# A change to a kernel

A Trainium2 kernel in raw Bass. Each change is traced through the code before it is run; then its result is given, and at the end why.

## The inputs

From the reference program:

~~~python
D_MODEL = 1024
BATCH = 1
SEQ = 1024
DEPTH = 2
DEC_BATCH = 8
DEC_SEQ = 1
PAST_LEN = 4096
PAGE_SIZE = 128
N_MIXERS = 2
N_CONV_LAYERS = (DEPTH + 1) // 2
N_ATTN_LAYERS = DEPTH // 2
CONV_WIDTH = 3
N_HEADS = 8
QK_NOPE_DIM = 128
QK_ROPE_DIM = 64
V_HEAD_DIM = 128
Q_LORA_RANK = 384
KV_LORA_RANK = 256
D_FF = 2816
ROPE_THETA = 10000.0
RMS_EPS = 1e-6
Q_BLOCK = 128
N_MOD = 6
ATTN_SCALE = (QK_NOPE_DIM + QK_ROPE_DIM) ** -0.5
kernel_name = 'hybrid_shortconv_mla_convffn_step'
~~~

The reference program's inputs, by name, type and shape:

~~~text
x_prompt: float32 [1, 1024, 1024]
x_sample: float32 [8, 1, 1024]
cache_kv_latent: float32 [1, 320, 128, 256]
cache_k_rope: float32 [1, 320, 128, 64]
state_mixconv: float32 [1, 8, 2, 1024]
state_ffnconv: float32 [2, 8, 2, 2816]
page_table: int32 [8, 32]
c_prompt: float32 [1, 1024]
c_sample: float32 [8, 1024]
mod_w: float32 [2, 1024, 6144]
mod_b: float32 [2, 6144]
norm_mix_pre: float32 [2, 1024]
norm_mix_post: float32 [2, 1024]
norm_ffn_pre: float32 [2, 1024]
norm_ffn_post: float32 [2, 1024]
sc_w_in: float32 [1, 1024, 3072]
sc_conv_w: float32 [1, 3, 1024]
sc_w_out: float32 [1, 1024, 1024]
mla_w_qa: float32 [1, 1024, 384]
mla_qa_norm: float32 [1, 384]
mla_w_qb: float32 [1, 384, 1536]
mla_w_kva: float32 [1, 1024, 320]
mla_kv_norm: float32 [1, 256]
mla_w_kvb: float32 [1, 256, 2048]
mla_w_o: float32 [1, 1024, 1024]
ffn_w_in: float32 [2, 1024, 5632]
ffn_conv_w: float32 [2, 3, 2816]
ffn_conv_b: float32 [2, 2816]
ffn_w_out: float32 [2, 2816, 1024]
~~~

## The kernel

This version passes the check below. Parts that the changes do not touch are left out, as marked.

~~~python
from contextlib import ExitStack, contextmanager
import numpy as np
import concourse.bass as bass
from concourse import mybir
F32 = mybir.dt.float32
F32R = mybir.dt.float32r
BF16 = mybir.dt.bfloat16
I32 = mybir.dt.int32
ALU = mybir.AluOpType
ACT = mybir.ActivationFunctionType
AX = mybir.AxisListType
P = 128
D = 1024
KD = D // P
TP = 1024
NS = 8
T = TP + NS
KT_TOK = TP // P
F = 2816
KF = F // P
UC, NU = T // 3, 3
PL = TP - (NU - 1) * UC
RB = UC // 4
H = 8
DN, DR, DV = 128, 64, 128
# ... lines 26 to 30 left out
EPS = 1e-6
SCALE = float(DN + DR) ** -0.5
NEG = -1e30
# ... lines 34 to 40 stand in the diff
    def __init__(self, slot, done, before, kt, loads):
        self.slot, self.done, self.before, self.kt, self.loads = slot, done, before, kt, loads
def block_plan():
    last, loads = [0] * 9, [0] * 9
    blocks, first = [], {}
    def add(stage, slots, kts, dmas=None):
        first[stage] = len(blocks)
        for n, (s, kt) in enumerate(zip(slots, kts)):
            loads[s] += 16 * (dmas[n] if dmas else 1)
            blocks.append(Block(s, len(blocks) + 1, last[s], kt, loads[s]))
            last[s] = len(blocks)
    resident = [5, 6, 7, 8, 0, 1, 2, 3]
    after = [4, 5] + [n % 5 for n in range(2 * KF - 2 + NU * KD * len(PARTS22))]
# ... lines 54 to 63 left out
class Tally:
    def __init__(self, n=0):
        self.n, self.loops = n, []
    def __call__(self, more=0):
        value = self.n + more
        for i, per in self.loops:
            value = i * per + value
        return value
    def add(self, k=1):
        self.n += k
def wait(eng, sem, value):
    if isinstance(value, int) and value <= 0:
        return
    eng.wait_ge(sem, value)
@contextmanager
def loop(eng, trips, per):
    entry = {t: t.n for t in per}
    with eng.Fori(0, trips) as i:
        for t, k in per.items():
            t.loops.append((i, k))
        yield i
    for t, k in per.items():
        assert t.n - entry[t] == k, (t.n - entry[t], k)
        t.n += (trips - 1) * k
        t.loops.pop()
def build(nc, ins, outs):
# ... lines 90 to 98 left out
        at = room[0]
# ... lines 100 to 102 left out
    def at(name, shape, off, dt=F32):
        assert name not in names
        names.add(name)
        return nc.alloc_sbuf_tensor_at(name, shape, dt, offset=off, align_bytes=8)
    T4, U4 = T * 4, UC * 4
    WB = KD * P * 4
    A_H = arena(2 * KD * T4)
    A_U = arena(38528)
    A_W = arena(4 * 2 * WB)
    A_A = arena(2 * KF * U4)
    A_C = arena(11136)
    A_S = arena(2752)
    assert room[0] <= nc.sbuf_usable_end, (room[0], nc.sbuf_usable_end)
    A_M, A_MW, A_MA = A_U, A_U + KD * T4, A_U + KD * T4 + 9 * WB
    xT = at("xT", [P, KD, T], A_U)
# ... lines 118 to 133 left out
    off = A_U + 2 * KD * U4 + 2 * WB
# ... lines 135 to 138 left out
    def small(name, shape, dt=F32):
        n = int(np.prod(shape[1:])) * (2 if dt == BF16 else 4)
        off = c0[0]
        c0[0] += (n + 31) // 32 * 32
        assert c0[0] <= A_S, name
        return at(name, shape, off, dt)
    modv = small("modv", [P, 2 * MODS * KD, MLANES])
    vec = small("vec", [P, 4, P])
    ident = small("ident", [P, P])
# ... lines 148 to 150 left out
    prev_mix = small("prev_mix", [P, KD, NS])
    prev_ffn = small("prev_ffn", [P, 2, KF, NS])
    sqx = [small("sqx0", [P, UC]), at("sqx1", [P, UC], A_S)]
    ss_x = at("ss_x", [P, UC], A_S + U4)
    tmp_s = small("tmp_s", [P, KD, NS])
    root_t = small("root_t", [P, 3, 4 * NU])
# ... lines 157 to 187 stand in the diff
    qn_hi = at("qn_hi", [P, KQ, T], A_M + KQ * T4, F32R)
    sqm = [at(f"sqm{i}", [P, T], A_M + (2 * KQ + i) * T4) for i in range(2)]
    kvbV = at("kvbV", [P, KC, H, DV], A_M + 2 * KQ * T4)
    kno = at("kno", [P, H, TP], A_M)
    v_sb = at("v_sb", [P, H, KT_TOK, DV], A_H)
    qno = at("qno", [P, H, T], A_H + KT_TOK * D * 4)
    assert KT_TOK * D * 4 + H * T4 <= 2 * KD * T4
    wn_hi = at("wn_hi", [P, KQ, H, DN], A_MW, F32R)
    off = slots_at[1]
# ... lines 197 to 203 left out
    off = A_MW
# ... lines 205 to 216 left out
    off = A_A + KQ * H * (DN + DR) * 4
    assert A_A - A_MA + KQ * H * (DN + DR) * 4 + 3 * T4 <= H * T4
    rsm = at("rsm", [P, T], off)
    off = A_MA
# ... lines 221 to 230 left out
    off = A_S
# ... lines 232 to 250 left out
    off = A_MW + KC * KTB + KTB // 2
# ... lines 252 to 255 left out
    off = kT_at[1] + KC * KTB + KTB // 2
# ... lines 257 to 263 left out
    off = (off + 31) // 32 * 32
# ... lines 265 to 267 left out
    with ExitStack() as ctx:
        ps = ctx.enter_context(nc.psum_tensor("ps", [P, 8, 512], F32))
        def bank(b):
            return ps[:, b, :]
        def upset(s):
            return ps[:, 3 * s:3 * s + NU, 0:UC]
        rs, stat_b = ps[:, 2, 0:UC], ps[0:RB, 2, UC:UC + 4]
        def chunked(ap):
            return ap.rearrange("p (c n) -> p c n", c=NU)
        def sem(name):
# ... lines 278 to 289 stand in the diff
        a_e, mul_done, conv_done, act_done = sem("a_e"), sem("mul_done"), sem("conv_done"), sem("act_done")
        g_ready, g_out = sem("g_ready"), [sem("g_out0"), sem("g_out1")]
# ... lines 292 to 295 left out
        so_added, sx_ready, sx_added = sem("so_added"), sem("sx_ready"), sem("sx_added")
        stat_ready, var_ready, root_ready = sem("stat_ready"), sem("var_ready"), sem("root_ready")
        inv_ready, rs_ready, invm_ready, rsm_ready = sem("inv_ready"), sem("rs_ready"), sem("invm_ready"), sem("rsm_ready")
        xc_in, t_done, x_new, x_out = sem("xc_in"), sem("t_done"), sem("x_new"), sem("x_out")
        u_ready, hh_ready, h_ready = sem("u_ready"), sem("hh_ready"), sem("h_ready")
# ... lines 301 to 341 left out
        def up_cols(c):
            return slice(c * UC, (c + 1) * UC)
        def ring(j):
            return bank(3 + j % 5)
        def kt_part(m, j):
# ... lines 347 to 352 stand in the diff
        AL0 = {"so": 0, "d0": 2, "op": 8, "d1": 11}
        def parts_of(d):
# ... lines 355 to 407 left out
        def _(sp):
            def load(n, src):
                k = blocks[n]
                wait(sp, w_done, k.before)
# ... lines 412 to 419 stand in the diff
            vrows(0, 123, kv_norm.rearrange("l (m p) -> (l m) p", p=P))
            for n, v in enumerate((n_mix_pre, n_mix_post, n_ffn_pre, n_ffn_post)):
                vrows(1, 16 * n, v.rearrange("l (m p) -> (l m) p", p=P))
            vrows(1, 64, ffn_conv_b.rearrange("l (m p) -> (l m) p", p=P))
            for l in range(2):
# ... lines 425 to 441 stand in the diff
                if d % 2 == 0:
                    for m in range(KD):
                        load(n + m, src[:, :, m * P:(m + 1) * P])
# ... lines 445 to 450 left out
            def load_ffn(l):
                n = first[f"f{l}"]
                for f in range(KF):
# ... lines 454 to 456 left out
            for f in range(KD):
# ... lines 458 to 466 stand in the diff
            for m in range(KC):
                load(n1 + m, block_cols(w_kva, m * P))
            src = w_kva.rearrange("(k p) m -> p k m", p=P)
            k = blocks[n1 + 2]
            wait(sp, w_done, k.before)
# ... lines 472 to 475 left out
            sp.wait_ge(h_ready, 3 * NU)
            sp.dma_start(wq_raw[:].rearrange("p k h n -> p k (h n)"), w_qb.rearrange("(k p) m -> p k m", p=P)
                         ).then_inc(wq_in, 16)
            for g in range(2):
                sp.dma_start(tabC[g * DR:(g + 1) * DR, :], rope_tab[0:DR, :]).then_inc(tab_in, 16)
                sp.dma_start(tabS[g * DR:g * DR + DR // 2, :], rope_tab[DR + DR // 2:P, :]).then_inc(tab_in, 16)
                sp.dma_start(tabS[g * DR + DR // 2:(g + 1) * DR, :], rope_tab[DR:DR + DR // 2, :]).then_inc(tab_in, 16)
# ... lines 483 to 485 left out
            sp.wait_ge(qn_r, NU)
# ... lines 487 to 508 left out
        def _(pool):
# ... lines 510 to 554 left out
            def down_moves(d):
# ... lines 556 to 566 left out
                pool.wait_ge(h_ready, NU * (d + 1) + 1)
# ... lines 568 to 572 left out
                store_x(d, 1)
# ... lines 574 to 580 stand in the diff
            load_act(0, 0)
            load_act(0, 1)
            store_tail(D, mix_p, mix_s[:, 1, :], 2)
# ... lines 584 to 637 left out
            for c in range(NU):
                for t0, n in y_tiles(c):
                    pool.wait_ge(yt_ea, yt + 1)
                    pool.wait_ge(yt_ed, yt + 1)
                    dst = y_sample if t0 == PL and c == NU - 1 else y_prompt[c * UC + t0:c * UC + t0 + n, :]
# ... lines 643 to 653 left out
            pool.wait_ge(state_out, 16 * 3)
# ... lines 655 to 657 left out
        def _(act):
            split = [0]
            def hi_to(n):
                while split[0] <= min(n, len(blocks) - 1):
                    k = blocks[split[0]]
                    act.wait_ge(raw_ready[k.slot], k.loads)
                    act.activation(w_hi[k.slot][:, 0:k.kt, :], w_raw[k.slot][:, 0:k.kt, :], ACT.Copy
                                   ).then_inc(hi_ready, 1)
                    split[0] += 1
# ... lines 667 to 692 stand in the diff
            def square_x(j, m, src, tiles):
                wait(act, x_new, KD * j + m + 1 - KD * NU if j >= NU else 0)
                wait(act, sx_added, 7 * j + max(1, m - 2) if m >= 2 else 7 * j - 1 + m)
                act.activation(tiles[m % 2][:], src[:, m, :], ACT.Square).then_inc(sx_ready, 1)
            def h_round(j, m, u, b):
                c = j % NU
                act.wait_ge(u_ready, KD * j + m + 1)
                if m == 0 and c == NU - 1:
                    act.activation(h_hi[:, :, TP:T], u[:, :, PL:UC], ACT.Copy)
                n = UC if c < NU - 1 else PL
                act.activation(h_hi[:, m, c * UC:c * UC + n], u[:, m, 0:n], ACT.Identity, bias=b[:, m, 0:1]
# ... lines 704 to 717 stand in the diff
                v, n = o_ready(d, c, m)
                act.wait_ge(v, n)
                i = KD * c + m
                if i == 0 and d != 2:
                    stage = ("sc", "f0", None, "f1")[d]
                    act.wait_ge(tail_out, 32 * (d + 1 if d < 2 else 3))
                    for u in range(2):
                        act.wait_ge(g_out[u], 8 * (UP0[stage] + (KF if d else KD)))
# ... lines 726 to 728 left out
                wait(act, so_added, k + max(1, m - 2) if m >= 2 else k - 1 + m)
# ... lines 730 to 732 left out
            def act_hi_group(d, i):
                c, k0, k1 = groups_of(d)[i]
                g = AL0[DOWN[d]] + i
                hi, _, raw = act_at(d, c, k0, k1)
# ... lines 737 to 740 left out
            def down8(d):
# ... lines 742 to 744 left out
                B = mod(l, 3)
# ... lines 746 to 790 left out
            def down22(d):
# ... lines 792 to 795 left out
                B = mod(1, 0)
# ... lines 797 to 842 left out
            def gate_hi(stage, f, dst):
                act.wait_ge(g_ready, UP0[stage] + f + 1)
                act.activation(dst[:, f, :], g_sb[f % 2][:, 0:UC], ACT.Copy).then_inc(gh_ready, 1)
            def conv_in(stage, f, n, parity):
                k = blocks[n]
                act.wait_ge(w_done, k.done)
                wait(act, conv_done, UP0[stage] + f)
                act.activation(chunked(a_sb[:, 2:2 + T]), upset(parity), ACT.Copy).then_inc(a_e, 1)
            hi_to(2)
            for f in range(KD):
                b = first["sc"] + 3 * f
                hi_to(b + 4)
                if f == 0:
# ... lines 856 to 863 stand in the diff
                act.preload_act_table(ACT.Silu)
                stage, n0 = f"f{l}", first[f"f{l}"]
                for f in range(KF):
                    b = n0 + 2 * f
                    hi_to(b + 3)
# ... lines 869 to 878 left out
            def square_root_m(n, k):
                act.wait_ge(varm_ready, n)
                act.activation(t_root[:, 0:k], t_var[:, 0:k], ACT.Sqrt).then_inc(rootm_ready, 1)
# ... lines 882 to 937 left out
            def vk_out(j, dst):
                act.wait_ge(vk_mm, j + 1)
                src = ring(j) if len(dst.shape) == 2 else ring(j).rearrange("p (h n) -> p h n", n=DV)
# ... lines 941 to 1022 left out
            act.activation(ovs[:], bank(0)[:, 0:H * NS].rearrange("p (h b) -> p h b", h=H), ACT.Copy).then_inc(ov_e, 1)
# ... lines 1024 to 1027 left out
        def _(dve):
            steps = Tally()
            split = [0]
            def step(ins):
                ins.then_inc(dve_step, 1)
                steps.add()
            def settle():
                dve.wait_ge(dve_step, steps())
            def lo_to(n):
                while split[0] <= min(n, len(blocks) - 1):
                    k = blocks[split[0]]
                    dve.wait_ge(hi_ready, k.done)
                    dve.tensor_tensor(w_lo[k.slot][:, 0:k.kt, :], w_raw[k.slot][:, 0:k.kt, :],
                                      w_hi[k.slot][:, 0:k.kt, :].bitcast(F32), ALU.subtract
                                      ).then_inc(w_ready, 1)
# ... lines 1043 to 1090 stand in the diff
                step(dve.tensor_tensor(w, dst, v, ALU.mult))
# ... lines 1092 to 1098 stand in the diff
                dve.wait_ge(root_ready, q)
                newton(4, inv_ready)
            def rs_in(q):
                dve.wait_ge(rs_ready, q)
            def add_squares(n, m, dst, tiles, sem_):
                wait(dve, sem_, n + m - 1)
                dve.tensor_tensor(dst[:], (tiles[0] if m == 1 else dst)[:], tiles[m % 2][:], ALU.add).then_inc(sem_, 1)
            def add_x(j, m, tiles):
                dve.wait_ge(sx_ready, KD * j + m + 1)
                add_squares(7 * j, m, ss_x, tiles, sx_added)
            def add_o(d, c, m):
# ... lines 1110 to 1128 stand in the diff
            def h_low(j, u, B, ms):
                c = j % NU
                n = UC if c < NU - 1 else PL
                for m in ms:
# ... lines 1133 to 1138 left out
                    if m == KD - 1:
                        ins.then_inc(h_ready, 1)
# ... lines 1141 to 1149 left out
            def scale_tiles(d, c, G, ms):
                n = UC if c < NU - 1 else PL
                t = 24 * d + KD * c
                for m in ms:
                    dve.scalar_tensor_tensor(o_sb[:, m, 0:n], o_sb[:, m, 0:n], G[:, m, 0:1], rs[:, 0:n],
                                             ALU.mult, ALU.mult).then_inc(t_done, 1)
                dve.wait_ge(xc_in, 16 * (NU * d + c + 1))
# ... lines 1157 to 1169 stand in the diff
            def act_lo_group(d, i):
                c, k0, k1 = groups_of(d)[i]
# ... lines 1172 to 1178 left out
            def down8(d, kt, t0):
                b, l, j0 = first[DOWN[d]], d // 2, NU * (d + 1)
                G, A, B = mod(l, 2), mod(l, 4), mod(l, 3)
# ... lines 1182 to 1236 left out
            def down22(d, t0):
# ... lines 1238 to 1240 left out
                G, A, B = mod(l, 5), mod(1, 1), mod(1, 0)
# ... lines 1242 to 1315 left out
            def gate(stage, f, n, parity):
                k = blocks[n]
                dve.wait_ge(w_done, k.done)
                wait(dve, g_out[f % 2], 8 * UP0[stage] + 16 * (f // 2))
                dve.tensor_tensor(chunked(g_sb[f % 2][:]), chunked(y_sb[:]), upset(parity), ALU.mult).then_inc(g_ready, 1)
# ... lines 1321 to 1324 left out
            def conv_start(h):
                dve.wait_ge(h_ready, h)
# ... lines 1327 to 1331 left out
            for f in range(KD):
                b = first["sc"] + 3 * f
                if f:
                    gate("sc", f - 1, b - 1, 1 - f % 2)
# ... lines 1336 to 1341 stand in the diff
                dve.tensor_tensor(chunked(a_sb[:, 2:2 + T]), chunked(a_sb[:, 2:2 + T]), upset(1 - f % 2), ALU.mult
                                  ).then_inc(mul_done, 1)
                lo_to(b + 5)
# ... lines 1345 to 1350 stand in the diff
            dve.sem_inc(tail_ready, 1)
            gate_low("sc", KD - 1, act8_hi, act8_lo)
            down8(0, KD, 0)
            def up(l):
                stage, n0 = f"f{l}", first[f"f{l}"]
                conv_start(NU * (2 * l + 2))
                for f in range(KF):
                    b = n0 + 2 * f
                    if f:
                        dve.wait_ge(act_done, l * KF + f)
# ... lines 1361 to 1367 left out
                dve.wait_ge(act_done, l * KF + KF)
                gate(stage, KF - 1, first[f"d{l}"] - 1, 1)
                dve.wait_ge(g_ready, UP0[stage] + KF)
# ... lines 1371 to 1542 left out
            dve.sem_inc(cmb_dve, 1)
# ... lines 1544 to 1549 left out
            dve.sem_inc(cmb_dve, 1)
# ... lines 1551 to 1557 left out
        def _(pe):
# ... lines 1559 to 1626 stand in the diff
                                    skip_group_check=True)
                return ins
            def spread(out, k0):
                for t in range(4):
# ... lines 1631 to 1636 stand in the diff
                token_sums(stat_b, ss_x).then_inc(stat_ready, 1)
            def stat_o(q, d, c):
                pe.wait_ge(so_added, 7 * (NU * d + c + 1))
                wait(pe, var_ready, q - 1)
                token_sums(stat_b, ss_o).then_inc(stat_ready, 1)
            def spread_x(q, d, c):
                pe.wait_ge(inv_ready, q)
                pe.wait_ge(t_done, 24 * d + KD * (c + 1))
                spread(rs, 0).then_inc(rs_ready, 1)
            def spread_o(q, d, c):
                pe.wait_ge(inv_ready, q)
                if d < 3 or c == 0:
                    pe.wait_ge(u_ready, KD * (NU * (d + 1) + c))
                else:
                    pe.wait_ge(t_done, 24 * d + KD * c)
# ... lines 1652 to 1662 stand in the diff
                    pe.matmul(o, w_hi[k.slot][:, t, :], h_hi[:, t, up_cols(c)], start=t == 0, stop=False)
                    pe.matmul(o, w_hi[k.slot][:, t, :], h_lo[:, t, up_cols(c)], start=False, stop=False)
                    ins = pe.matmul(o, w_lo[k.slot][:, t, :], h_hi[:, t, up_cols(c)], start=False, stop=t == KD - 1)
# ... lines 1666 to 1675 left out
            def out_tile(d, c, m, between):
# ... lines 1677 to 1681 left out
                for n, (k0, k1) in enumerate(parts):
# ... lines 1683 to 1691 left out
                    hi, lo, _ = act_at(d, c, k0, k1)
# ... lines 1693 to 1747 left out
            def ahead(d, a, v):
                h = NU * (d + 1)
                pe.wait_ge(h_ready, h + 2)
                wait(pe, o_e, 24 * d + 16 + 4)
# ... lines 1752 to 1757 left out
                pe.wait_ge(h_ready, h + 3)
# ... lines 1759 to 1761 left out
            for c in range(NU):
# ... lines 1763 to 1778 stand in the diff
                ahead(2 * l, b, b + 1)
                for f in range(1, KF):
# ... lines 1781 to 1790 left out
            def spread_m(n):
# ... lines 1792 to 1795 left out
                else:
                    pe.wait_ge(lat_r, 1)
                    wait(pe, qn_t, n - 3)
# ... lines 1799 to 1913 left out
            def scores(n):
# ... lines 1915 to 1922 left out
                for b in range(i // 4 + 1):
# ... lines 1924 to 1926 left out
                    if b == i // 4:
                        pe.matmul(out[:, k1 - P:k1], ident_b[:], mask_b[:], start=False, stop=False,
                                  skip_group_check=True)
# ... lines 1930 to 1977 left out
            def decode_scores(m):
# ... lines 1979 to 1984 left out
                for k in range(KC):
                    for g in range(4):
                        pe.matmul(rows(g), qlat[:, k, b, :], kT[z][k][:, g * 512:(g + 1) * 512], start=k == 0, stop=False,
                                  skip_group_check=True)
# ... lines 1989 to 2036 left out
            for k in range(KC):
                o = bank(3)[:, k * NS * H:(k + 1) * NS * H]
                pe.matmul(o, lat_row[:, k * P:(k + 1) * P], e_diag[:].rearrange("p b h -> p (b h)"), start=True, stop=False,
                          skip_group_check=True)
# ... lines 2041 to 2063 left out
def rope_table():
    half = DR // 2
# ... lines 2066 to 2070 left out
def kernel(**inputs):
# ... lines 2072 to 2074 left out
    arrays, ins, outs = {}, [], []
    for name in _INS:
# ... lines 2077 to 2082 left out
        ins.append(nc.dram_tensor(f"in_{name}", a.shape, mybir.dt.from_np(a.dtype), kind="ExternalInput").ap())
    arrays["in_rope"] = rope_table()
    ins.append(nc.dram_tensor("in_rope", (P, T), F32, kind="ExternalInput").ap())
    for name, shape in _OUTS:
        outs.append(nc.dram_tensor(f"out_{name}", shape, F32, kind="ExternalOutput").ap())
# ... lines 2088 to 2090 left out
~~~

## The check

Each version is built for the chip and then run in the instruction-level simulator with its race detector on. The run must end, and the outputs must be finite and agree with the reference within bounds. A version can fail by a data race, a semaphore race, a deadlock, NaN or inf, wrong values, a read of memory that it has not written, or a refusal by the build. The simulator fills memory that was never written with NaN and refuses most reads of bytes that still belong to an earlier tile. The race detector takes semaphore waits and drains, with what follows from them, as order. Queue order serves between TensorE's matmuls and transposes, except in the row-tile case below; on another engine it does not order a compute instruction's write after an earlier compute instruction's read, whatever the distance. It also counts as data races, when nothing orders them, two engines on one PSUM bank and 32-partition quadrant, reads included; two matmuls from different row tiles of one tiling mode into one bank and quadrant; and two Pool instructions in which different Q7 cores both read or both write the same 16 partitions, the cores being counted from each operand's start partition. A wait on an engine's compute instruction covers its earlier compute instructions. Most reads of SBUF or PSUM bytes last written under another tensor's name are refused, padding included.

## Change 1, to the kernel above

~~~diff
--- before.py
+++ after.py
@@ -34,7 +34,8 @@
 TAIL = 2 + NS
 MODS = 6
 MLANES = 1 + NS
-MB = 512
+MH = 3 * D
+MG = MH // 8
 PARTS8 = [(0, 8)]
 PARTS22 = [(0, 8), (8, 16), (16, 22)]
 class Block:
@@ -157,31 +158,35 @@
     t_var, t_root, t_inv = root_t[0:RB, 0, :], root_t[0:RB, 1, :], root_t[0:RB, 2, :]
     rows16 = small("rows16", [P, 2 * NS], I32)
     part8 = small("part8", [P, 1], I32)
+    csT = small("csT", [P, KD, MLANES])
     VA, VB = vec[:, 0, :], vec[:, 1, :]
     v_modb, v_scw, v_qan, v_kvn = VA[:, 0:96], VA[:, 96:120], VA[:, 120:123], VA[:, 123:125]
     v_norm = VB[:, 0:64]
     v_cb = VB[:, 64:108]
     x_in = at("x_in", [P, KT_TOK, D], A_H)
-    mod_raw = [at(f"mod_raw{b}", [P, KD, MB], A_H + KT_TOK * D * 4 + b * KD * MB * 4) for b in range(2)]
-    off = A_A
+    mod_raw = [at(f"mod_raw{b}", [P, MH], o + i * MH * 4)
+               for b, (o, i) in enumerate(((A_W, 0), (A_W, 1), (A_H + KT_TOK * D * 4, 0), (A_H + KT_TOK * D * 4, 1)))]
+    mod_late = [at(f"mod_late{b}", [P, MH], A_A + 2 * KD * U4 + b * MH * 4) for b in range(3)]
+    u8 = at("u8", [P, KD, UC], A_A)
+    sqs = [at(f"sqs{i}", [P, UC], A_A + KD * U4 + i * U4) for i in range(2)]
+    off = A_A + KD * U4 + 2 * U4
     xs_in = at("xs_in", [NS, D], off); off += D * 4
     c_in = at("c_in", [MLANES, D], off); off += D * 4
     packs = at("packs", [P, 4, P], off); off += 4 * P * 4
     mix_in = at("mix_in", [2 * NS, D], off); off += D * 4
     ffn_in = at("ffn_in", [2 * NS, 2, F], off); off += 2 * F * 4
     csil = at("csil", [MLANES, D], off); off += D * 4
-    csT = at("csT", [P, KD, MLANES], off); off += 512
     ptmp = at("ptmp", [P, KF, NS], off); off += 1024
-    mrow = [at(f"mrow{i}", [MLANES, MB], off + i * MB * 4) for i in range(2)]; off += 2 * MB * 4
+    mrow = [at("mrow0", [P, 2, MG], off)]; off += 2 * MG * 4
     assert off <= A_A + 2 * KF * U4
-    u8 = at("u8", [P, KD, UC], A_A)
-    sqs = [at(f"sqs{i}", [P, UC], A_A + KD * U4 + i * U4) for i in range(2)]
     off = A_U
     a_sb = at("a_sb", [P, 2 + T], off); off += (2 + T) * 4 + 24
     y_sb = at("y_sb", [P, T], off); off += T4
     g_sb = [at(f"g_sb{i}", [P, T], off + i * T4) for i in range(2)]; off += 2 * T4
     tail = at("tail", [P, KF, TAIL], off); off += KF * TAIL * 4 + 16
     tail_t = at("tail_t", [TAIL, F], A_U)
+    off = (off + 31) // 32 * 32
+    mrow.append(at("mrow1", [P, 2, MG], off)); off += 2 * MG * 4
     assert off <= slots_at[4] and F * 4 <= 3 * T4
     q_raw = at("q_raw", [P, KQ, T], A_M)
     qn_lo = at("qn_lo", [P, KQ, T], A_M, F32R)
@@ -278,12 +283,12 @@
             return ctx.enter_context(nc.semaphore(name))
         const_ready = sem("const_ready")
         vec_in, c_loaded, mix_loaded, ffn_loaded = sem("vec_in"), sem("c_loaded"), sem("mix_loaded"), sem("ffn_loaded")
-        x_loaded, xs_loaded, state_out = sem("x_loaded"), sem("xs_loaded"), sem("state_out")
+        x_loaded, xs_loaded, state_out = [sem("x_loaded0"), sem("x_loaded1")], sem("xs_loaded"), sem("state_out")
         csil_ready = sem("csil_ready")
         setup_t, setup_e = sem("setup_t"), sem("setup_e")
-        xt_t, xt_e = sem("xt_t"), sem("xt_e")
-        mod_loaded = [sem("mod_loaded0"), sem("mod_loaded1")]
-        mod_mm, mrow_e = sem("mod_mm"), sem("mrow_e")
+        xt_t, xt_ea, xt_ed = sem("xt_t"), sem("xt_ea"), sem("xt_ed")
+        mod_loaded = [sem(f"mod_loaded{b}") for b in range(4)]
+        mod_mm, mod_ea, mod_ed = sem("mod_mm"), sem("mod_ea"), sem("mod_ed")
         mod_t, mod_done = sem("mod_t"), sem("mod_done")
         raw_ready = [sem(f"raw_ready{i}") for i in range(9)]
         hi_ready, w_ready, w_done = sem("hi_ready"), sem("w_ready"), sem("w_done")
@@ -347,6 +352,21 @@
             if j < 8:
                 return kT[m % 2][j // 4][:, (j % 4) * 512:(j % 4 + 1) * 512]
             return kTr[m % 2][:, (j - 8) * 512:(j - 7) * 512]
+        def mod_tile(j):
+            if j < KD:
+                return mod_raw[j % 4], j % 4, 16 * (j // 4 + 1)
+            b = (j - KD) % 3
+            return mod_late[b], b, 32 + 16 * ((j - KD) // 3 + 1)
+        def mod_src(j):
+            h, k = j // KD, j % KD
+            return mod_w[h // 2][k * P:(k + 1) * P, h % 2 * MH:(h % 2 + 1) * MH]
+        MOD_STEPS = {p: (KD + 2 * i, KD + 2 * i + 1) for i, p in enumerate((1, 2, 3, 4, 6, 7, 8, 9, 11, 12, 13, 14))}
+        MOD_PART = {j: p for p, js in MOD_STEPS.items() for j in js}
+        MOD_TURN = {5: 1, 10: 2, 15: 3}
+        def modg(h, b):
+            return modv[:, h * 24 + 12 * b:h * 24 + 12 * (b + 1), :].rearrange("p (g i) c -> p i g c", g=4)
+        def modb(h, b):
+            return v_modb[:, h * 24 + 12 * b:h * 24 + 12 * (b + 1)].rearrange("p (g i) -> p i g", g=4)
         blocks, first = block_plan()
         UP0 = {"sc": 0, "f0": KD, "f1": KD + KF}
         DOWN = ["so", "d0", "op", "d1"]
@@ -412,8 +432,23 @@
                 sp.dma_start(w_raw[k.slot][:, 0:k.kt, :], src).then_inc(raw_ready[k.slot], 16)
             def vrows(t, r0, src):
                 sp.dma_start(packs[r0:r0 + src.shape[0], t, :], src).then_inc(vec_in, 16)
+            def load_mod(j):
+                dst, b, _ = mod_tile(j)
+                if KD <= j < KD + 3:
+                    sp.wait_ge(setup_e, 3)
+                if j >= KD + 3:
+                    sp.wait_ge(mod_mm, j - 2)
+                elif 4 <= j < KD:
+                    sp.wait_ge(mod_mm, j - 3)
+                sp.dma_start(dst[:], mod_src(j)).then_inc(mod_loaded[b], 16)
             sp.dma_start(c_in[0:1, :], c_prompt).then_inc(c_loaded, 16)
             sp.dma_start(c_in[1:MLANES, :], c_sample).then_inc(c_loaded, 16)
+            for z in range(2):
+                sp.dma_start(x_in[:, 4 * z:4 * z + 4, :], x_prompt[512 * z:512 * z + 512, :].rearrange("(t p) d -> p t d", p=P)
+                             ).then_inc(x_loaded[z], 16)
+            sp.dma_start(xs_in[:], x_sample).then_inc(xs_loaded, 16)
+            for j in range(4):
+                load_mod(j)
             vrows(0, 0, mod_b.rearrange("l (m p) -> (l m) p", p=P))
             vrows(0, 96, sc_conv_w.rearrange("k (m p) -> (k m) p", p=P))
             vrows(0, 120, qa_norm.rearrange("l (m p) -> (l m) p", p=P))
@@ -425,17 +460,9 @@
                 vrows(2 + l, 0, ffn_conv_w[l].rearrange("k (m p) -> (k m) p", p=P))
             sp.dma_start(mix_in[:], state_mix.rearrange("b k d -> (b k) d")).then_inc(mix_loaded, 16)
             sp.dma_start(ffn_in[:], state_ffn.rearrange("l b k d -> (b k) l d")).then_inc(ffn_loaded, 16)
-            sp.dma_start(x_in[:], x_prompt.rearrange("(t p) d -> p t d", p=P)).then_inc(x_loaded, 16)
-            sp.dma_start(xs_in[:], x_sample).then_inc(xs_loaded, 16)
-            mods = Tally(1)
-            for l in range(2):
-                with loop(sp, MODS, {mods: 2}) as i:
-                    for b in range(2):
-                        c = sp.snap(i * (2 * MB) + b * MB)
-                        sp.wait_ge(mod_mm, mods())
-                        mods.add()
-                        sp.dma_start(mod_raw[b][:], mod_w[l][:, bass.ds(c, MB)].rearrange("(k p) m -> p k m", p=P)
-                                     ).then_inc(mod_loaded[b], 16)
+            for j in range(4, KD):
+                load_mod(j)
+            sp.wait_ge(mod_mm, 6)
             def load_down(d, w):
                 src = w.rearrange("(k p) m -> p k m", p=P)
                 n = first[DOWN[d]]
@@ -458,9 +485,15 @@
                 for u, c in enumerate((D, 2 * D, 0)):
                     n = 3 * f + u
                     if n == 4:
+                        for j in range(KD, KD + 3):
+                            load_mod(j)
                         sp.wait_ge(h_ready, NU)
                         sp.wait_ge(x_saved, 16 * NU)
                     load(n, block_cols(sc_w_in, c + f * P))
+                    for j in range(KD + 3, 4 * KD):
+                        if MOD_PART[j - 3] + 5 == n:
+                            load_mod(j)
+            sp.wait_ge(mod_mm, 4 * KD)
             load_down(0, sc_w_out)
             load_ffn(0)
             n1 = first["m1"]
@@ -574,7 +607,8 @@
                 pool.wait_ge(h_ready, NU * (d + 1) + 2)
                 load_x(d, 2)
                 store_x(d, 2)
-            pool.wait_ge(xt_e, 2 * (KT_TOK + 1))
+            pool.wait_ge(xt_ea, KT_TOK + 1)
+            pool.wait_ge(xt_ed, KT_TOK + 1)
             for c in range(NU):
                 pool.dma_start(x_d[c], xT[:, :, up_cols(c)]).then_inc(x_saved, 16)
             store_g("sc", KD)
@@ -667,26 +701,14 @@
             act.preload_act_table(ACT.Silu)
             act.wait_ge(c_loaded, 32)
             act.activation(csil[:], c_in[:], ACT.Silu).then_inc(csil_ready, 1)
-            n = 0
             for t in range(KT_TOK + 1):
                 w = P if t < KT_TOK else NS
-                for half in range(2):
-                    act.wait_ge(xt_t, n + 1)
-                    act.activation(xT[:, 4 * half:4 * half + 4, t * P:t * P + w],
-                                   bank(5 + n % 3).rearrange("p (k t) -> p k t", k=4)[:, :, 0:w], ACT.Copy
-                                   ).then_inc(xt_e, 1)
-                    n += 1
-            mms, turned = Tally(2), Tally(-2)
-            def mod_evac():
-                for b in range(2):
-                    act.wait_ge(mod_mm, mms(1))
-                    wait(act, mod_t, turned(1))
-                    mms.add()
-                    turned.add()
-                    act.activation(mrow[b][:], bank(b)[0:MLANES, :], ACT.Copy).then_inc(mrow_e, 1)
-            mod_evac()
-            with loop(act, 2 * MODS - 1, {mms: 2, turned: 2}):
-                mod_evac()
+                act.wait_ge(xt_t, 2 * t + 1)
+                act.activation(xT[:, 0:4, t * P:t * P + w], bank(3 + 2 * t % 3).rearrange("p (k t) -> p k t", k=4)[:, :, 0:w],
+                               ACT.Copy).then_inc(xt_ea, 1)
+            def mod_evac(h):
+                act.wait_ge(mod_mm, KD * (h + 1))
+                act.activation(mrow[h > 0][:, 0, :], bank(6)[:, 0:MG], ACT.Copy).then_inc(mod_ea, 1)
             def root(q):
                 act.wait_ge(var_ready, q)
                 act.activation(t_root[:, 0:4], t_var[:, 0:4], ACT.Sqrt).then_inc(root_ready, 1)
@@ -704,14 +726,17 @@
                                ).then_inc(hh_ready, 1)
             def mod(l, kind):
                 return modv[:, (l * MODS + kind) * KD:(l * MODS + kind + 1) * KD, :]
-            act.wait_ge(xt_e, 2 * (KT_TOK + 1))
             act.preload_act_table(ACT.Sqrt)
+            act.wait_ge(xt_ea, KT_TOK + 1)
+            act.wait_ge(xt_ed, KT_TOK + 1)
             for c in range(NU):
                 for m in range(KD):
                     square_x(c, m, xT[:, :, up_cols(c)], sqs)
-                root(c + 1)
-                if c == 0:
-                    hi_to(1)
+            act.wait_ge(var_ready, NU)
+            act.activation(t_root, t_var, ACT.Sqrt).then_inc(root_ready, NU)
+            mod_evac(0)
+            hi_to(1)
+            for c in range(NU):
                 for m in range(KD):
                     h_round(c, m, u8, mod(0, 0))
             def out_tile(d, c, m):
@@ -856,8 +881,14 @@
                     act.wait_ge(x_saved, 16 * NU)
                 else:
                     gate_hi("sc", f - 1, act8_hi)
+                if f == 5:
+                    mod_evac(3)
                 conv_in("sc", f, b, f % 2)
+                if f == 3:
+                    mod_evac(2)
                 hi_to(b + 5)
+                if f == 1:
+                    mod_evac(1)
             gate_hi("sc", KD - 1, act8_hi)
             down8(0)
             def up(l):
@@ -1043,48 +1074,53 @@
                     split[0] += 1
             dve.wait_ge(rows_ready, 1)
             dve.tensor_scalar(part8[:], part8[:], 4, None, ALU.arith_shift_right).then_inc(rows_ready, 1)
+            step(dve.memset(ps[:, 6:8, :], 0.0))
+            settle()
+            dve.sem_inc(setup_e, 1)
             dve.wait_ge(setup_t, 1)
-            for t, r in enumerate((125, 108, 66, 66)):
-                step(dve.tensor_copy(vec[:, t, 0:r], bank(0)[:, t * P:t * P + r]))
-            dve.wait_ge(setup_t, 2)
             dve.tensor_copy(csT[:], bank(1)[:, 0:KD * MLANES].rearrange("p (k c) -> p k c", k=KD)).then_inc(setup_e, 1)
-            settle()
-            def taps(b, kt, w, dst):
-                state = bank(b)[:, 0:kt * 2 * NS].rearrange("p (m b k) -> p m b k", m=kt, b=NS)
+            for t in range(KT_TOK + 1):
+                w = P if t < KT_TOK else NS
+                dve.wait_ge(xt_t, 2 * t + 2)
+                dve.tensor_copy(xT[:, 4:8, t * P:t * P + w],
+                                bank(3 + (2 * t + 1) % 3).rearrange("p (k t) -> p k t", k=4)[:, :, 0:w]).then_inc(xt_ed, 1)
+            def taps(src, kt, w, dst):
+                state = src.rearrange("p (m b k) -> p m b k", m=kt, b=NS)
                 for k, out in ((0, dst), (1, ptmp[:, 0:kt, :])):
                     step(dve.tensor_tensor(out, state[:, :, :, k],
                                            w[:, k * kt:(k + 1) * kt].unsqueeze(2).to_broadcast([P, kt, NS]), ALU.mult))
                 settle()
                 step(dve.tensor_tensor(dst, dst, ptmp[:, 0:kt, :], ALU.add))
                 settle()
-            dve.wait_ge(setup_t, 3)
-            taps(2, KD, v_scw, prev_mix[:])
-            for l in range(2):
-                dve.wait_ge(setup_t, 4 + l)
-                taps(3 + l, KF, vec[:, 2 + l, :], prev_ffn[:, l])
-            dve.sem_inc(setup_e, 1)
-            mods = Tally()
-            with loop(dve, MODS, {mods: 4}) as i:
-                for b in range(4):
-                    mods.add()
-                    dve.wait_ge(mod_t, mods())
-                    m0 = i * 16 + 4 * b
-                    dve.tensor_tensor(modv[:, bass.ds(m0, 4), :],
-                                      bank(2 + b % 2)[:, 0:4 * MLANES].rearrange("p (m c) -> p m c", m=4),
-                                      v_modb[:, bass.ds(m0, 4)].unsqueeze(2).to_broadcast([P, 4, MLANES]),
-                                      ALU.add).then_inc(mod_done, 1)
-            dve.wait_ge(mod_done, 4 * MODS)
+            def vectors_in():
+                dve.wait_ge(setup_t, 2)
+                for t, r in enumerate((125, 108, 66, 66)):
+                    step(dve.tensor_copy(vec[:, t, 0:r], bank(0)[:, t * P:t * P + r]))
+                settle()
+                dve.wait_ge(setup_t, 5)
+                taps(bank(2)[:, 0:2 * NS * KD], KD, v_scw, prev_mix[:])
+                for l, src in enumerate((bank(2)[:, P:P + 2 * NS * KF], bank(1)[:, P:P + 2 * NS * KF])):
+                    taps(src, KF, vec[:, 2 + l, :], prev_ffn[:, l])
+                dve.sem_inc(setup_e, 1)
             def mod(l, kind):
                 return modv[:, (l * MODS + kind) * KD:(l * MODS + kind + 1) * KD, :]
             def gain(n, l):
                 return v_norm[:, (2 * n + l) * KD:(2 * n + l + 1) * KD].unsqueeze(2).to_broadcast([P, KD, MLANES])
-            for l in range(2):
-                for s in range(2):
-                    step(dve.scalar_tensor_tensor(mod(l, 3 * s + 1), mod(l, 3 * s + 1), 1.0, gain(2 * s, l),
-                                                  ALU.add, ALU.mult))
-                    step(dve.tensor_tensor(mod(l, 3 * s + 2), mod(l, 3 * s + 2), gain(2 * s + 1, l), ALU.mult))
-            settle()
-            def newton(k, sem_):
+            def mod_evac(h):
+                dve.wait_ge(mod_mm, KD * (h + 1))
+                dve.tensor_copy(mrow[h > 0][:, 1, :], bank(7)[:, 0:MG]).then_inc(mod_ed, 1)
+            def mod_finish(h):
+                l, s = h // 2, h % 2
+                dve.wait_ge(mod_t, h + 1)
+                for b in range(2):
+                    dve.tensor_tensor(modg(h, b), bank(6 + b)[:, 0:MG].rearrange("p (i g w) -> p i g w", g=4, w=32)[:, :, :, 0:MLANES],
+                                      modb(h, b).unsqueeze(3).to_broadcast([P, 3, 4, MLANES]), ALU.add).then_inc(mod_done, 1)
+                dve.wait_ge(mod_done, 2 * (h + 1))
+                step(dve.scalar_tensor_tensor(mod(l, 3 * s + 1), mod(l, 3 * s + 1), 1.0, gain(2 * s, l),
+                                              ALU.add, ALU.mult))
+                step(dve.tensor_tensor(mod(l, 3 * s + 2), mod(l, 3 * s + 2), gain(2 * s + 1, l), ALU.mult))
+                settle()
+            def newton(k, sem_, by=1):
                 dst, v, w = t_inv[:, 0:k], t_var[:, 0:k], t_root[:, 0:k]
                 step(dve.reciprocal(dst, w))
                 settle()
@@ -1092,7 +1128,7 @@
                 settle()
                 step(dve.scalar_tensor_tensor(w, w, -0.5, dst, ALU.mult, ALU.mult))
                 settle()
-                dve.scalar_tensor_tensor(dst, w, 1.5, dst, ALU.add, ALU.mult).then_inc(sem_, 1)
+                dve.scalar_tensor_tensor(dst, w, 1.5, dst, ALU.add, ALU.mult).then_inc(sem_, by)
             def inv_root(q):
                 dve.wait_ge(stat_ready, q)
                 dve.tensor_scalar(t_var[:, 0:4], stat_b, 1.0 / D, EPS, ALU.mult, ALU.add).then_inc(var_ready, 1)
@@ -1110,19 +1146,19 @@
                 if m:
                     dve.wait_ge(o_e, 24 * d + KD * c + m + 1)
                     add_squares(7 * (NU * d + c), m, ss_o, sq, so_added)
-            def modulate_s(j, x, u, A, B):
+            def modulate_s(j, x, u, A, B, rs):
                 step(dve.tensor_tensor(tmp_s[:], x[:, :, -NS:], A[:, :, 1:MLANES], ALU.mult))
                 settle()
                 step(dve.tensor_tensor(tmp_s[:], tmp_s[:], rs[:, PL:UC].unsqueeze(1).to_broadcast([P, KD, NS]), ALU.mult))
                 settle()
                 step(dve.tensor_tensor(u[:, :, PL:UC], tmp_s[:], B[:, :, 1:MLANES], ALU.add))
                 settle()
-            def modulate(j, x, u, A, B):
+            def modulate(j, x, u, A, B, rs=rs):
                 c = j % NU
                 n = UC
                 if c == NU - 1:
                     n = PL
-                    modulate_s(j, x, u, A, B)
+                    modulate_s(j, x, u, A, B, rs)
                 for m in range(KD):
                     dve.scalar_tensor_tensor(u[:, m, 0:n], x[:, m, 0:n], A[:, m, 0:1], rs[:, 0:n], ALU.mult, ALU.mult
                                              ).then_inc(u_ready, 1)
@@ -1157,13 +1193,20 @@
                 for m in ms:
                     dve.wait_ge(t_done, t + m + 1)
                     dve.tensor_tensor(xc[:, m, 0:n], xc[:, m, 0:n], o_sb[:, m, 0:n], ALU.add).then_inc(x_new, 1)
-            dve.wait_ge(xt_e, 2 * (KT_TOK + 1))
             for c in range(NU):
+                wait(dve, stat_ready, c)
                 for m in range(1, KD):
                     add_x(c, m, sqs)
-                inv_root(c + 1)
+            dve.wait_ge(stat_ready, NU)
+            dve.tensor_scalar(t_var, ps[0:RB, 2, UC:UC + 4 * NU], 1.0 / D, EPS, ALU.mult, ALU.add).then_inc(var_ready, NU)
+            dve.wait_ge(root_ready, NU)
+            newton(4 * NU, inv_ready, NU)
+            vectors_in()
+            mod_evac(0)
+            mod_finish(0)
+            for c in range(NU):
                 rs_in(c + 1)
-                modulate(c, xT[:, :, up_cols(c)], u8, mod(0, 1), mod(0, 0))
+                modulate(c, xT[:, :, up_cols(c)], u8, mod(0, 1), mod(0, 0), bank((2, 5, 2)[c])[:, 0:UC])
                 if c == 0:
                     lo_to(1)
                 h_low(c, u8, mod(0, 0), range(KD))
@@ -1336,6 +1379,12 @@
                 lo_to(b + 4)
                 if f:
                     gate_low("sc", f - 1, act8_hi, act8_lo)
+                if f == 2:
+                    mod_finish(1)
+                if f == 3:
+                    mod_evac(2)
+                if f == 5:
+                    mod_evac(3)
                 dve.wait_ge(a_e, f + 1)
                 k = blocks[b + 1]
                 dve.wait_ge(w_done, k.done)
@@ -1345,6 +1394,12 @@
                 dve.wait_ge(mul_done, f + 1)
                 conv("sc", f, v_scw, KD, prev_mix)
                 dve.wait_ge(conv_done, f + 1)
+                if f == 1:
+                    mod_evac(1)
+                if f == 3:
+                    mod_finish(2)
+                if f == 5:
+                    mod_finish(3)
             gate("sc", KD - 1, first["so"] - 1, (KD - 1) % 2)
             dve.wait_ge(g_ready, KD)
             settle()
@@ -1559,68 +1614,36 @@
             def trans(out, in_):
                 r = in_.shape[0]
                 return pe.transpose(out, in_, ident[0:r, 0:r])
-            pe.sem_inc(mod_mm, 2)
-            pe.wait_ge(const_ready, 5)
-            pe.wait_ge(vec_in, 16 * 11)
-            for t, r in enumerate((125, 108, 66, 66)):
-                ins = trans(bank(0)[:, t * P:t * P + r], packs[0:r, t, :])
-            ins.then_inc(setup_t, 1)
-            pe.wait_ge(csil_ready, 1)
-            for k in range(KD):
-                ins = trans(bank(1)[:, k * MLANES:(k + 1) * MLANES], csil[:, k * P:(k + 1) * P])
-            ins.then_inc(setup_t, 1)
-            pe.wait_ge(mix_loaded, 16)
-            for k in range(KD):
-                ins = trans(bank(2)[:, k * 2 * NS:(k + 1) * 2 * NS], mix_in[:, k * P:(k + 1) * P])
-            ins.then_inc(setup_t, 1)
-            pe.wait_ge(ffn_loaded, 16)
-            for l in range(2):
-                for k in range(KF):
-                    ins = trans(bank(3 + l)[:, k * 2 * NS:(k + 1) * 2 * NS], ffn_in[:, l, k * P:(k + 1) * P])
-                ins.then_inc(setup_t, 1)
-            pe.wait_ge(x_loaded, 16)
-            pe.wait_ge(xs_loaded, 16)
-            for n in range(2 * (KT_TOK + 1)):
-                t, half = n // 2, n % 2
-                wait(pe, xt_e, n - 2)
-                for k in range(4):
-                    c = (4 * half + k) * P
-                    src = x_in[:, t, c:c + P] if t < KT_TOK else xs_in[:, c:c + P]
-                    w = P if t < KT_TOK else NS
-                    ins = trans(bank(5 + n % 3)[:, k * P:k * P + w], src)
-                ins.then_inc(xt_t, 1)
-            pe.wait_ge(setup_e, 2)
-            mods, evacs, turns = [Tally(), Tally()], Tally(), Tally()
-            def mod_product(b):
-                mods[b].add(16)
-                pe.wait_ge(mod_loaded[b], mods[b]())
-                wait(pe, mrow_e, evacs(-1))
-                evacs.add()
-                for k in range(KD):
-                    ins = pe.matmul(bank(b)[0:MLANES, :], csT[:, k, :], mod_raw[b][:, k, :],
-                                    start=k == 0, stop=k == KD - 1)
+            def mod_product(j):
+                src, b, n = mod_tile(j)
+                h, k = j // KD, j % KD
+                pe.wait_ge(mod_loaded[b], n)
+                if k == 0:
+                    wait(pe, mod_done, 2 * h)
+                for g in range(8):
+                    ins = pe.matmul(bank(6 + g // 4)[32 * (g % 4):32 * (g % 4) + MLANES, 0:MG], csT[:, k, :],
+                                    src[:, g * MG:(g + 1) * MG], start=k == 0, stop=k == KD - 1, skip_group_check=True)
                 ins.then_inc(mod_mm, 1)
-            def mod_turn(b):
-                pe.wait_ge(mrow_e, turns(1))
-                wait(pe, mod_done, turns(-1))
-                turns.add()
-                for m in range(4):
-                    ins = pe.matmul(bank(2 + b)[:, m * MLANES:(m + 1) * MLANES], mrow[b][:, m * P:(m + 1) * P],
-                                    ident[0:MLANES, 0:MLANES], start=True, stop=True)
+            def mod_turn(h):
+                pe.wait_ge(mod_ea, h + 1)
+                pe.wait_ge(mod_ed, h + 1)
+                for b in range(2):
+                    for i in range(3):
+                        ins = trans(bank(6 + b)[:, i * P:(i + 1) * P], mrow[h > 0][:, b, i * P:(i + 1) * P])
                 ins.then_inc(mod_t, 1)
-            mod_product(0)
-            mod_product(1)
-            mod_turn(0)
-            mod_product(0)
-            mod_turn(1)
-            mod_product(1)
-            mod_turn(0)
-            with loop(pe, 2 * MODS - 2, {mods[0]: 16, mods[1]: 16, evacs: 2, turns: 2}):
-                mod_product(0)
-                mod_turn(1)
-                mod_product(1)
-                mod_turn(0)
-            mod_turn(1)
+            def mods_after(p):
+                for j in MOD_STEPS.get(p, ()):
+                    mod_product(j)
+                if p in MOD_TURN:
+                    mod_turn(MOD_TURN[p])
+            def first_stat(c):
+                pe.wait_ge(sx_added, 7 * (c + 1))
+                token_sums(ps[0:RB, 2, UC + 4 * c:UC + 4 * c + 4], ss_x).then_inc(stat_ready, 1)
+            def first_spread(c):
+                pe.wait_ge(inv_ready, NU)
+                if c == 2:
+                    pe.wait_ge(u_ready, KD)
+                spread(bank((2, 5, 2)[c])[:, 0:UC], 4 * c).then_inc(rs_ready, 1)
             def token_sums(out, src):
                 for t in range(src.shape[1] // RB):
                     ins = pe.matmul(out[:, t:t + 1], src[:, t * RB:(t + 1) * RB], ones[:, 0:1], start=True, stop=True,
@@ -1631,6 +1654,55 @@
                     ins = pe.matmul(out[:, t * RB:(t + 1) * RB], t_inv[:, k0 + t:k0 + t + 1].to_broadcast([RB, P]),
                                     ident[0:RB, 0:RB], start=True, stop=True, skip_group_check=True)
                 return ins
+            pe.wait_ge(const_ready, 5)
+            pe.wait_ge(csil_ready, 1)
+            for k in range(KD):
+                ins = trans(bank(1)[:, k * MLANES:(k + 1) * MLANES], csil[:, k * P:(k + 1) * P])
+            ins.then_inc(setup_t, 1)
+            for n in range(2 * (KT_TOK + 1)):
+                t, half = n // 2, n % 2
+                if n in (0, 8):
+                    pe.wait_ge(x_loaded[n // 8], 16)
+                if n == 2 * KT_TOK:
+                    pe.wait_ge(xs_loaded, 16)
+                if n >= 3:
+                    pe.wait_ge((xt_ea, xt_ed)[(n - 3) % 2], (n - 3) // 2 + 1)
+                for k in range(4):
+                    c = (4 * half + k) * P
+                    src = x_in[:, t, c:c + P] if t < KT_TOK else xs_in[:, c:c + P]
+                    w = P if t < KT_TOK else NS
+                    ins = trans(bank(3 + n % 3)[:, k * P:k * P + w], src)
+                ins.then_inc(xt_t, 1)
+            pe.wait_ge(setup_e, 2)
+            mod_product(0)
+            first_stat(0)
+            mod_product(1)
+            mod_product(2)
+            first_stat(1)
+            mod_product(3)
+            first_stat(2)
+            pe.wait_ge(vec_in, 16 * 11)
+            for t, r in enumerate((125, 108, 66, 66)):
+                ins = trans(bank(0)[:, t * P:t * P + r], packs[0:r, t, :])
+            ins.then_inc(setup_t, 1)
+            mod_product(4)
+            mod_product(5)
+            pe.wait_ge(var_ready, NU)
+            pe.wait_ge(mix_loaded, 16)
+            for k in range(KD):
+                ins = trans(bank(2)[:, k * 2 * NS:(k + 1) * 2 * NS], mix_in[:, k * P:(k + 1) * P])
+            ins.then_inc(setup_t, 1)
+            pe.wait_ge(ffn_loaded, 16)
+            for l in range(2):
+                for k in range(KF):
+                    ins = trans(bank(2 - l)[:, P + k * 2 * NS:P + (k + 1) * 2 * NS], ffn_in[:, l, k * P:(k + 1) * P])
+                ins.then_inc(setup_t, 1)
+            mod_product(6)
+            mod_product(7)
+            mod_turn(0)
+            pe.wait_ge(setup_e, 3)
+            for c in range(NU):
+                first_spread(c)
             def stat_x(q, j):
                 pe.wait_ge(sx_added, 7 * (j + 1))
                 wait(pe, var_ready, q - 1)
@@ -1652,11 +1724,6 @@
                 spread(rs, 0).then_inc(rs_ready, 1)
             def q_post(d, c):
                 return NU + 6 * d + (2 * c if d < 3 else c) + 1
-            for c in range(NU):
-                stat_x(c + 1, c)
-                pe.wait_ge(inv_ready, c + 1)
-                wait(pe, u_ready, KD * c)
-                spread(rs, 0).then_inc(rs_ready, 1)
             def product(n, o, c, between=None):
                 k = blocks[n]
                 for t in range(KD):
@@ -1763,16 +1830,21 @@
                 pe.wait_ge(h_ready, c + 1)
                 up_part(b, 0, [c])
                 up_part(b + 1, 1, [c])
+            mods_after(1)
             pe.wait_ge(a_e, 1)
             up_part(b + 2, 0, range(NU))
+            mods_after(2)
             for f in range(1, KD):
                 p, n = f % 2, b + 3 * f
                 pe.wait_ge(mul_done, f)
                 up_part(n, p, range(NU))
+                mods_after(3 * f)
                 pe.wait_ge(g_ready, f)
                 up_part(n + 1, 1 - p, range(NU))
+                mods_after(3 * f + 1)
                 pe.wait_ge(a_e, f + 1)
                 up_part(n + 2, p, range(NU))
+                mods_after(3 * f + 2)
             down(0, KD, 1, 0)
             def ffn(l):
                 b, u0 = first[f"f{l}"], UP0[f"f{l}"]
~~~

### Trace

1. Hunks, in order.
 - Constants: MB out; MH = 3072, MG = 384.
 - Layout: csT becomes a small tensor. mod_raw becomes four [P, 3072] tiles, two in A_W and two in A_H. mod_late is three tiles in A_A. u8 and sqs now precede the staging inputs. mrow0 is in A_A and mrow1 is in A_U after tail.
 - Semaphores: x_loaded is split in two, xt_e becomes xt_ea/xt_ed, four mod_loaded, mod_ea/mod_ed.
 - Helpers: mod_tile, mod_src, MOD_STEPS, MOD_TURN, modg, modb.
 - SP: load_mod calls at the start, before block 0 and inside the sc loop.
 - Pool: waits on xt_ea and xt_ed.
 - ACT: half of the xT copies, one batched root, mod_evac(0..3).
 - DVE: memset of banks 6 and 7, other half of xT, vectors_in, mod_evac and mod_finish, batched newton, rs in banks 2, 5, 2.
 - PE: new setup order, mod products in banks 6/7, mods_after between up parts.

2. xT transposes. PE uses `bank(3 + n % 3)` and for n >= 3 waits on the copy of n-3: n=3 waits xt_ea >= 1, n=4 waits xt_ed >= 1, n=17 waits xt_ea >= 8. ACT reads `3 + 2 * t % 3`, which is n=2t, and DVE reads n=2t+1. Each bank is therefore released before it is rewritten. The squares wait for 9 and 9, and n=8 takes x_loaded[1] with t=4. This closes.

3. PSUM groups of a mod product. Group g writes 9 rows at partition 32*(g%4) of bank 6 + g//4, 384 columns, 1536 bytes. Do the starts clear each other? Each group has its own bank × quadrant, and the Trainium skill's PSUM page gives the zero region as bank × written quadrants, so no. Rows 9 to 31 are read by the evacuations; `memset(ps[:, 6:8, :], 0.0)` with settle and setup_e >= 2 supplies them for h=0, and full transposes supply them later.

4. Counts of mod products. h=0 takes j=0..7. h=1 takes p = 1,2,3,4, and turn 1 is at p=5, h=2 at p = 6..9 with turn 2 at 10, h=3 at 11..14 with turn 3 at 15. `wait(pe, mod_done, 2 * h)` at k=0 matches two increments per finish. DVE evacuates h=1 at the end of f=1, when PE's p=4 needs only g_ready >= 1, already given. mod_finish(1) in f=2 needs mod_t >= 2, from p=5 after a_e >= 2, which ACT supplies in f=1. No cycle appears.

5. Early tile reuse. j=4..7 wait mod_mm >= j-3, which frees tile j-4. Blocks 0 to 3 load into A_W after `sp.wait_ge(mod_mm, 6)`; tiles 0 and 1 served j = 0,1,4,5, all done at 6. h_hi overlays x_in and tile 2, but h_round waits u_ready, which follows mod_finish(0) and so product 7. Closed.

6. First statistics. Three stat outputs sit at columns 344 to 355 of bank 2. The mix and ffn transposes overwrite bank 2 only after var_ready >= 3, the DVE read. The spreads wait setup_e >= 3, so the tap reads are over. The third spread rewrites bank 2 after u_ready >= 8, when modulate(0) has read it. Bank 5 is rewritten by up_part after h_ready >= 3. The batched increments of 3 on var_ready, root_ready and inv_ready keep later thresholds valid. Closed.

7. mrow1. Offset in A_U: a_sb 4160, y_sb 4128, g_sb 8256, tail 896, sum 17440; mrow1 ends at 20512. That lies over xT. DVE writes it at f=1 after a_e, and ACT issued that copy behind x_saved. Reuse for h=2 waits mod_mm >= 24, and PE issues those products after turn 1. Closed.

8. A_A layout in bytes, U4 = 1376. u8 ends at 11008, sqs at 13760, xs_in 17856, c_in 21952, packs 24000, mix_in 28096, ffn_in 50624, csil 54720, ptmp 55744, mrow0 58816. The area holds 60544, so the asserts hold. mod_late starts at 22016 with 12288 each: tile 0 reaches 34304, tile 1 46592, tile 2 58880. Tile 2 therefore covers ffn_in's end, csil, ptmp and all of mrow0.

9. Is mrow0 free when tile 2 is loaded? For j=10 the only wait is `if KD <= j < KD + 3: sp.wait_ge(setup_e, 3)`. The call stands at n == 4, before `sp.wait_ge(h_ready, NU)` and before the x_saved wait. Earlier SP waits are mod_mm >= 6 and the w_done thresholds of blocks 0 to 3. The slot list for these is left out, but the passing code's guard at n == 4 shows them to be first uses; their w_done could not be positive without products that follow h_ready.

10. Who supplies setup_e = 3? vectors_in ends with `dve.sem_inc(setup_e, 1)`. Only after it does DVE run `mod_evac(0)`, writing mrow[0][:, 1, :]. ACT writes mrow[0][:, 0, :] after mod_mm >= 8. PE reads both halves in mod_turn(0) after mod_ea and mod_ed. Reaching 3 thus covers packs, mix_in, ffn_in, csil and ptmp, yet comes before any use of mrow0 on DVE.

11. Could another chain order them? The DMA of j=10 waits for neither mod_t nor mod_done, and neither evacuation waits on mod_loaded for a late tile. mod_mm >= 6 does not imply products 6 and 7. So the 12288-byte DMA write per partition and the two mrow0 writes, plus the transposes' reads, have no order in either direction. On every schedule this pair is unordered. If the DMA lands between evacuation and turn, PE would read bytes last written as mod_late2.

12. Remaining late loads: j=11 waits mod_mm >= 9, which frees tile 0; j=31 waits >= 29. Sound. mod_late0's first bytes overlay packs, consumed before setup_e 3, and u8 and sqs lie below 22016.

13. Forecast: the counts, banks and other overlays close. The mod_late2 load against mrow0 stays open and is independent of timing, so a data race is the expected first report; a refused read of foreign bytes is a lesser alternative.

Verdict before the run: it fails with a data race (chance of passing: 5 in 100).

### Result

The version failed with a semaphore race.

~~~text
SemaphoreRace: SP (I-271) increments semaphore 117:mod_loaded2 from 32 to 48 and is not ordered after PE (I-8261)'s wait for it >= 32, which can be met by SP (I-258) (incremented it to 32) and also by this update: on hardware the wait may pass after either.
~~~

## Trying a fix

The message sets SP's increment of mod_loaded2 from 32 to 48 against PE's wait for 32. mod_tile gives that threshold to j=6; j=10 reuses b=2 and needs 48. Before loading j=10, SP has only mod_mm >= 6, which covers products 0 to 5, and setup_e >= 3. PE's earlier transposes release vectors_in, so neither proves product 6's wait passed. The new late-load guard `sp.wait_ge(setup_e, 3)` sets this off; j=8 and j=9 have their predecessors covered. The repair must also close step 11's mod_late2 overlap with mrow0. mod_mm >= 8 would cure the message, but not that overlap. mod_t >= 1 follows all eight product waits, both mrow0 evacuations and the PE transposes reading it. Later late loads wait for the product three places earlier.

~~~diff
--- before.py
+++ after.py
@@ -437,4 +437,5 @@
                 if KD <= j < KD + 3:
                     sp.wait_ge(setup_e, 3)
+                    sp.wait_ge(mod_t, 1)
                 if j >= KD + 3:
                     sp.wait_ge(mod_mm, j - 2)
~~~

PE raises mod_t to 1 on the last transpose of mod_turn(0), after product 6 and both mrow0 evacuations, so the increment to 48 and the overlapping DMA are ordered. Products 0 to 7 and blocks 0 to 3 are issued before this SP wait, and the turn needs no late tile, so no cycle is seen. No space or count changes. A fault in the left-out slot layout or later bank users remains the main risk. Chance of passing: 84 in 100.

The patched version failed with a data race.

~~~text
RaceCondition: Single-core race (core 0)
WRITE(u8_115) without proper synchronization with prior op READ(u8_115) which is DVE instruction #67, but this WRITE is only synchronized with DVE instructions through #64.
Prior Instruction I-4434 : DVE TensorScalarPtr wait:S[hh_ready]>=1 out=[dt.float32r@h_lo_51_set:[[8256, 128], [1, 344]]] in=[dt.float32@u8_115_set:[[2752, 128], [1, 344]], dt.float32@modv_91_set:[[864, 128], [1, 1]], dt.float32@h_hi_50_set:[[8256, 128], [1, 344]]] op0=AluOpType.add reverse0=False op1=AluOpType.subtract reverse1=False apply_transpose=False is_tensor_scalar_addr=False is_scalar_tensor_tensor=True is_tensor_tensor_scan=False negate_second_output=False 
[cut]
~~~

### A second try, on top of the first

The mod_loaded2 race is gone, and a fault it hid now shows. The message, cut after the prior instruction, names a write of u8 synchronized with DVE only through #64, while DVE's h_low read is #67. DVE queue order does not protect that read. The likely write is the next modulate. In the old loop, stat_x and inv_root put a fresh inv_ready after h_low(c - 1), so rs_ready covered those reads. The batch gives inv_ready before all three chunks: first_spread(1) waits for nothing newer, and first_spread(2) waits only u_ready >= 8. Thus rs_in(2) covers none of h_low(0), and rs_in(3) none of h_low(1). DVE must wait for h_ready >= c before reusing u8. That count rises at each h_low's last tile, covers earlier reads, and retains both batches.

~~~diff
--- before.py
+++ after.py
@@ -1208,4 +1208,5 @@
             for c in range(NU):
                 rs_in(c + 1)
+                wait(dve, h_ready, c)
                 modulate(c, xT[:, :, up_cols(c)], u8, mod(0, 1), mod(0, 0), bank((2, 5, 2)[c])[:, 0:UC])
                 if c == 0:
~~~

The waits demand 1 and 2 completions that DVE has already issued, so they cannot deadlock. They also cover ACT's u8 reads, since h_low waits for hh_ready, and the sample columns rewritten by modulate_s in the last chunk. No count or allocation changes. The remaining risk is another ordering edge lost through the batched statistics, or an overlap later in the sc loop that this race hid; the printed mrow1 and bank 6 and 7 waits look complete. Chance of passing: 77 in 100.

The patched version passed the check.

The run confirms that both reported races are gone; the patched version was not run on a chip, and no run tested the `mod_t` wait against the `mrow0` overlap alone. The `mod_t` wait cures the semaphore race by real order. It is wider than needed: j=8 and j=9 also wait for `mod_t`, though `mod_late0` and `mod_late1` end below `mrow0`, so the new wait could be confined to j=10. The `h_ready` wait meets the check's rule for DVE: the read in `h_low` and the rewrite in `modulate` both stand in DVE's one in-order queue, so no harm on a chip is shown for `u8`. The second try's sentence that DVE must wait for `h_ready` >= c is too wide. It holds for c=1, but for c=2 the `settle` waits in `modulate_s` come after `h_low(1)` and before the first write of `u8`, so they already cover those reads.

## Why change 1 failed

Two rules decide. For a wait for at least a count, a later increment is safe if it is ordered after the wait or after the increments that the wait counted. Before the change, each load after the first on a `mod_loaded` semaphore waited for the `mod_mm` of the preceding product on that buffer. For `u8`, the check's stated rule is that queue order off TensorE does not order a write after an earlier read; the `settle` waits in `newton` for each later chunk had covered those reads.

A chip could be harmed by the first. Nothing else orders j=6's landing before j=10's issue, and the Trainium skill's DMA page says two DMAs in flight on one semaphore can meet a wait before the first has landed. Product 6 could then read stale `mod_raw` bytes (not run).

The trace in hindsight. No step counted `mod_loaded`. Step 4 counted products, `mod_done` and turns, and step 12 called the late loads from j=11 on sound, which they are, but looked only at tile reuse. Step 11 even wrote that `mod_mm` >= 6 "does not imply products 6 and 7", but applied this only to `mrow0`. Tabulating `mod_tile` for j=2, 6, 10 gives 16, 32, 48 on one semaphore.

The `mrow0` overlap of steps 8 to 11 stands by the code, though no run reported it: `mod_late2` covers 46592 to 58880 and `mrow0` 55744 to 58816. In the patched version `mod_t` >= 1 orders the evacuations and the transposes before that load.

Step 13 ranked the overlap first wrongly. Both evacuations into `mrow0` wait for `mod_mm` >= 8, which comes after PE's wait for product 6, so the semaphore conflict is likely met earlier. Its statement that the counts close is false for `mod_loaded`.

The trace also missed the reuse of `u8`, which the run of the first try reported. Step 6 followed the spreads and `bank((2, 5, 2)[c])` but not the tile that `modulate` writes and `h_low` reads. Asking what the removed per-chunk `inv_root` had ordered on DVE itself would have shown it.

To carry over. When a change reuses a DMA semaphore for a later buffer, list every increment and every wait value on it, and check that each increment is ordered after the consumer's wait for the previous value, or after the increments which that wait counted. A guard that frees some other tile shows this only if it also covers that wait or those increments. When a change batches steps that stood inside a loop, also list which reads their waits covered for the buffers that the loop still reuses.
